# A change to a kernel

A Trainium2 kernel in Tile. Each change is traced through the code before it is run; then its result is given, and at the end why.

## The inputs

From the reference program:

~~~python
D_MODEL = 2048
BATCH = 1
SEQ = 256
DEPTH = 2
DEC_BATCH = 8
DEC_SEQ = 8
PAST_LEN = 2048
PAGE_SIZE = 128
N_MEM = 256
MEM_HEADS = 4
MEM_WIDTH = D_MODEL // 4
MEM_HEAD_DIM = MEM_WIDTH // MEM_HEADS
TOKEN_WIDTH = D_MODEL - MEM_WIDTH
CONV_WIDTH = 3
WINDOW = 128
HEAD_DIM = 64
N_HEADS = TOKEN_WIDTH // HEAD_DIM
N_KV_HEADS = 4
GROUP = N_HEADS // N_KV_HEADS
KV_WIDTH = N_KV_HEADS * HEAD_DIM
D_FF = ((8 * D_MODEL + 3 * 256 - 1) // (3 * 256)) * 256
N_CONV_LAYERS = (DEPTH + 1) // 2
N_ATTN_LAYERS = DEPTH // 2
EPS = 1e-6
kernel_name = "hybrid_conv_swa_sink_memxattn_decoder_step"
_drawn_inputs = setup_inputs
def setup_inputs(seed: int = 0) -> dict:
    key = jax.random.key(seed)
    ks = jax.random.split(key, 24)
    f32 = jnp.float32
    nrm = lambda k, shape, scale: jax.random.normal(k, shape, f32) * scale
    gain = lambda k, shape: 1.0 + 0.01 * jax.random.normal(k, shape, f32)
    d = D_MODEL
    return {
        "x_prompt": nrm(ks[0], (BATCH, SEQ, d), 1.0),
        "x_sample": nrm(ks[1], (DEC_BATCH, DEC_SEQ, d), 1.0),
        "mem_prompt": nrm(ks[2], (BATCH, N_MEM, d), 1.0),
        "state_conv": nrm(ks[3], (N_CONV_LAYERS, DEC_BATCH, CONV_WIDTH - 1, TOKEN_WIDTH), 1.0),
        "cache_win_k": nrm(ks[4], (N_ATTN_LAYERS, DEC_BATCH, WINDOW, N_KV_HEADS, HEAD_DIM), 1.0),
        "cache_win_v": nrm(ks[5], (N_ATTN_LAYERS, DEC_BATCH, WINDOW, N_KV_HEADS, HEAD_DIM), 1.0),
        "cache_mem_k": nrm(ks[6], (DEPTH, DEC_BATCH, N_MEM, MEM_HEADS, MEM_HEAD_DIM), 1.0),
        "cache_mem_v": nrm(ks[7], (DEPTH, DEC_BATCH, N_MEM, MEM_HEADS, MEM_HEAD_DIM), 1.0),
        "norm_mix": gain(ks[8], (DEPTH, d)),
        "norm_mem": gain(ks[9], (DEPTH, d)),
        "w_mem_kv": nrm(ks[10], (DEPTH, d, 2 * MEM_WIDTH), d ** -0.5),
        "norm_ffn": gain(ks[11], (DEPTH, d)),
        "w_gate": nrm(ks[12], (DEPTH, d, D_FF), d ** -0.5),
        "w_up": nrm(ks[13], (DEPTH, d, D_FF), d ** -0.5),
        "w_down": nrm(ks[14], (DEPTH, D_FF, d), D_FF ** -0.5),
        "conv_w_in": nrm(ks[15], (N_CONV_LAYERS, d, 3 * TOKEN_WIDTH + MEM_WIDTH), d ** -0.5),
        "conv_w": nrm(ks[16], (N_CONV_LAYERS, CONV_WIDTH, TOKEN_WIDTH), CONV_WIDTH ** -0.5),
        "conv_w_out": nrm(ks[17], (N_CONV_LAYERS, TOKEN_WIDTH + MEM_WIDTH, d), (TOKEN_WIDTH + MEM_WIDTH) ** -0.5),
        "attn_w_in": nrm(ks[18], (N_ATTN_LAYERS, d, TOKEN_WIDTH + 2 * KV_WIDTH + MEM_WIDTH), d ** -0.5),
        "attn_sinks": nrm(ks[19], (N_ATTN_LAYERS, N_HEADS), 0.5),
        "attn_w_out": nrm(ks[20], (N_ATTN_LAYERS, TOKEN_WIDTH + MEM_WIDTH, d), (TOKEN_WIDTH + MEM_WIDTH) ** -0.5),
        "norm_final": gain(ks[21], (d,)),
    }
def setup_inputs(seed=0):
    import zlib
    import numpy as np
    out = dict(_drawn_inputs(seed))
    spreads = {}
    factors = {'norm_mix': 3.512,
     'norm_mem': 31.459,
     'norm_ffn': 27.669,
     'attn_sinks': 64.0,
     'norm_final': 30.404,
     'cache_mem_k': 4.026,
     'cache_mem_v': 3.916}
    for name, (base, spread) in spreads.items():
        noise = np.random.default_rng([zlib.crc32(name.encode()), seed]).standard_normal(out[name].shape)
        drawn = base * np.exp(spread * noise) if base else spread * noise
        out[name] = __import__('jax').numpy.asarray(drawn.astype(out[name].dtype))
    for name, factor in factors.items():
        out[name] = (out[name] * factor).astype(out[name].dtype)
    return out
~~~

## The kernel

This version passes the check below.

~~~python
from contextlib import ExitStack
import numpy as np
import concourse.bass as bass
import concourse.tile as tile
from concourse import mybir
from concourse._compat import with_exitstack
F32 = mybir.dt.float32
F32R = mybir.dt.float32r
AF = mybir.ActivationFunctionType
ALU = mybir.AluOpType
AX = mybir.AxisListType
PSUM = bass.MemoryType.PSUM
P = 128
D = 2048
KT = D // P
TP = 256
TS = 64
T = TP + TS
NB = 8
NM = 256
MH = 4
TW = 1536
NT = TW // P
DFF = 5632
FT = DFF // P
PARTS = (15, 15, 14)
CH = 8
SUB = 4
EPS = 1e-6
NEG = -3.0e38
MIXED = [NT + h for h in range(MH)] + list(range(NT))
OUT_K = ((MIXED,), (MIXED[:10], MIXED[10:]))
def _stream_order():
    order = []
    for i in (1, 0):
        order += [("w_mem_kv", i, k, n) for k in range(KT) for n in range(MH)]
        order += [("w_mem_kv", i, k, MH + n) for k in range(KT) for n in range(MH)]
    conv_n = [3 * NT + h for h in range(MH)]
    for j in range(NT):
        conv_n += [NT + j, 2 * NT + j, j]
    attn_n = list(range(NT, NT + 8)) + list(range(NT))
    for i in range(2):
        w_in, w_out, ns = (("conv_w_in", "conv_w_out", conv_n), ("attn_w_in", "attn_w_out", attn_n))[i]
        order += [(w_in, 0, k, n) for n in ns for k in range(KT)]
        for ks in OUT_K[i]:
            order += [(w_out, 0, k, n) for n in range(KT) for k in ks]
        f0 = 0
        for np_ in PARTS:
            for j in range(f0, f0 + np_):
                order += [("w_gate", i, k, j) for k in range(KT)]
                order += [("w_up", i, k, j) for k in range(KT)]
            order += [("w_down", i, k, n) for n in range(KT) for k in range(f0, f0 + np_)]
            f0 += np_
    return order
ORDER = _stream_order()
NCH = len(ORDER) // CH
assert NCH * CH == len(ORDER)
HEADS = [(12 * p + t, 12 * p + 6 + t) for p in range(2) for t in range(6)]
@with_exitstack
def decoder_kernel(ctx, tc, I, O):
    nc = tc.nc
    wraw = ctx.enter_context(tc.tile_pool(name="wraw", bufs=4))
    whl = ctx.enter_context(tc.tile_pool(name="whl", bufs=6))
    big = ctx.enter_context(tc.tile_pool(name="big", bufs=1))
    cst = ctx.enter_context(tc.tile_pool(name="cst", bufs=1))
    wk = ctx.enter_context(tc.tile_pool(name="wk", bufs=2))
    sm = ctx.enter_context(tc.tile_pool(name="sm", bufs=4))
    mm = ctx.enter_context(tc.tile_pool(name="mm", bufs=3, space=PSUM))
    at = ctx.enter_context(tc.tile_pool(name="at", bufs=5, space=PSUM))
    dram = ctx.enter_context(tc.tile_pool(name="dram", bufs=1, space=bass.MemoryType.DRAM))
    raws, ready = {}, {}
    state = {"raw": 0, "next": 0, "at": 0, "step": 0, "units": 2}
    behind, due = {}, {}
    def fetch(upto):
        while state["raw"] < min(upto, NCH):
            c = state["raw"]
            raws[c] = wraw.tile([P, CH * P], F32, tag="raw", name=f"raw{c}")
            if c:
                ins = nc.sync.dma_start(raws[c], I["w"][c])
            else:
                nc.sync.dma_start(raws[c][:, :SUB * P], I["w"][c][:, :SUB * P])
                load_memory(0, 1)
                ins = nc.sync.dma_start(raws[c][:, SUB * P:], I["w"][c][:, SUB * P:])
            state["raw"] += 1
            if c in behind:
                with tc.issue_after(ins.ins):
                    behind.pop(c)()
    def prepare(upto):
        while state["next"] < min(upto, NCH * CH // SUB):
            g = state["next"]
            c, o = g * SUB // CH, g * SUB % CH * P
            fetch(c + 1)
            part = raws[c][:, o:o + SUB * P]
            hi = whl.tile([P, SUB * P], F32R, tag="hi", name=f"hi{g}")
            lo = whl.tile([P, SUB * P], F32R, tag="lo", name=f"lo{g}")
            nc.scalar.activation(hi, part, AF.Copy)
            nc.vector.tensor_tensor(lo, part, hi.bitcast(F32), ALU.subtract)
            ready[g] = (hi, lo)
            state["next"] += 1
            if g * SUB % CH == 0 and c in due:
                due.pop(c)()
    AHEAD = 4
    def weights(what, n=1):
        i = state["at"]
        assert ORDER[i][0] == what
        state["at"] = i + n
        g = i // SUB
        prepare(g + AHEAD)
        for old in [k for k in ready if k < g]:
            del ready[old]
        hi, lo = ready[g]
        s = slice((i % SUB) * P, (i % SUB + n) * P)
        return hi[:, s], lo[:, s]
    def load(name, shape, eng=nc.gpsimd):
        t = cst.tile(shape, F32, tag=name, name=name)
        eng.dma_start(t, I[name])
        return t
    ones = cst.tile([P, P], F32, tag="ones", name="ones")
    nc.vector.memset(ones, 1.0)
    eps = cst.tile([P, 1], F32, tag="eps", name="eps")
    nc.vector.memset(eps, EPS)
    gains = load("gains", [P, 7 * KT], nc.scalar)
    mem = big.tile([P, KT, NM], F32, tag="xl", name="mem")
    x = big.tile([P, KT, T], F32, tag="x", name="x")
    cmask = cst.tile([P, 384 + 136 + P + 4], F32, tag="cmask", name="cmask")
    mask_p = cmask[:, 0:384]
    mask_s = cmask[:, 384:520]
    ident = cmask[:, 520:648]
    own4 = cmask[:, 648:652]
    convw = cst.tile([P, NT * 3], F32, tag="convw", name="convw")
    cstate = cst.tile([P, NT, NB, 2], F32, tag="cstate", name="cstate")
    sinkp = cst.tile([P, NT, 2], F32, tag="sinkp", name="sinkp")
    sinks = cst.tile([P, 2], F32, tag="sinks", name="sinks")
    def load_memory(k0, k1):
        nc.sync.dma_start(mem[:, k0:k1], I["memT"][:, k0:k1])
    def load_x(k):
        nc.sync.dma_start(x[:, k:k + 4], I["xT"][:, k:k + 4])
    def load_rest():
        for t, name in ((cmask, "cmask"), (convw, "convw"), (cstate, "cstate"), (sinkp, "sinkp"), (sinks, "sinks")):
            nc.sync.dma_start(t, I[name])
    cached = {}
    def load_cached(i, h, which):
        if h == MH:
            i, h = i + 1, 0
        if i < 2:
            cached[which, i, h] = []
            for g in range(2):
                t = wk.tile([P, 4, NM], F32, tag="ca", name=f"{which}{i}_{h}_{g}", bufs=4)
                nc.sync.dma_start(t, I[which][i, h, :, 4 * g:4 * g + 4])
                cached[which, i, h].append(t)
    behind[0] = lambda: (load_memory(1, 2), load_memory(2, 4))
    for c in range(1, 7):
        behind[c] = lambda c=c: load_memory(2 * c + 2, 2 * c + 4)
    rowsq = cst.tile([P, 5, 2], F32, tag="rowsq", name="rowsq")
    def load_rows(j):
        piece = wk.tile([P, 4, NM], F32, tag="ca", name=f"rows{j}", bufs=4)
        flat = piece.rearrange("p a b -> p (a b)")
        nc.sync.dma_start(flat, I["rows"][j // 2, :, j % 2 * (D // 2):(j % 2 + 1) * (D // 2)])
        def square():
            nc.scalar.activation(flat, flat, AF.Square, accum_out=rowsq[:, j // 2, j % 2:j % 2 + 1])
        return square
    def rows_behind(c, j):
        def issue():
            due[c + 1] = load_rows(j)
        behind[c] = issue
    for j in range(4):
        rows_behind(8 + j, j)
    behind[12] = load_rest
    for c in range(4):
        behind[13 + 2 * c] = lambda c=c: load_x(4 * c)
    for j in range(4, 10):
        rows_behind(18 + 2 * (j - 4) if j < 6 else 16 + j, j)
    behind[29] = lambda: load_cached(0, 0, "cmk")
    behind[31] = lambda: load_cached(0, 0, "cmv")
    behind[NCH // 2] = lambda: nc.sync.dma_start(O["wk_c"], I["cwk"][:, 8:])
    behind[NCH // 2 + 8] = lambda: nc.sync.dma_start(O["wv_c"], I["cwv"][:, 8:])
    def gain(row, k):
        return gains[:, row * KT + k:row * KT + k + 1]
    def split_scaled(hi, lo, src, g):
        nc.scalar.activation(hi, src, AF.Copy, scale=g)
        nc.vector.scalar_tensor_tensor(lo, src, g, hi.bitcast(F32), ALU.mult, ALU.subtract)
    def split(hi, lo, src):
        nc.scalar.activation(hi, src, AF.Copy)
        nc.vector.tensor_tensor(lo, src, hi.bitcast(F32), ALU.subtract)
    class SumSq:
        def __init__(self, n, name):
            self.acc, self.n, self.name = None, n, name
        def add(self, src):
            if self.acc is None:
                self.acc = wk.tile([P, T], F32, tag="acc", name=f"acc_{self.name}", bufs=1)
                nc.gpsimd.tensor_tensor(self.acc[:, :self.n], src, src, ALU.mult)
            else:
                sq = wk.tile([P, T], F32, tag="sq", name=f"sq_{self.name}", bufs=2)
                nc.gpsimd.tensor_tensor(sq[:, :self.n], src, src, ALU.mult)
                nc.gpsimd.tensor_tensor(self.acc[:, :self.n], self.acc[:, :self.n], sq[:, :self.n], ALU.add)
    def rsqrt(out, total, n):
        v = wk.tile([P, T], F32, tag="sq", name="rs_v", bufs=2)[:, :n]
        r = wk.tile([P, T], F32, tag="sq", name="rs_r", bufs=2)[:, :n]
        nc.vector.tensor_scalar(v, total, 1.0 / D, EPS, ALU.mult, ALU.add)
        nc.scalar.activation(r, v, AF.Sqrt)
        nc.vector.reciprocal(r, r)
        nc.vector.tensor_tensor(v, v, r, ALU.mult)
        nc.vector.tensor_tensor(v, v, r, ALU.mult)
        nc.vector.tensor_scalar(v, v, -0.5, 1.5, ALU.mult, ALU.add)
        nc.vector.tensor_tensor(out, r, v, ALU.mult)
    def spread(out, cols, n):
        m = cols.shape[1]
        dg = wk.tile([P, m, P], F32, tag="e", name="dgs", bufs=2)
        nc.vector.tensor_tensor(dg, ident.unsqueeze(1).broadcast_to([P, m, P]), cols.unsqueeze(2).broadcast_to([P, m, P]),
                                ALU.mult)
        ps = at.tile([P, 512], F32, tag="at", name="spread")
        nc.tensor.matmul(ps[:, :n], lhsT=ones, rhs=dg.rearrange("p m q -> p (m q)")[:, :n], start=True, stop=True)
        nc.scalar.activation(out, ps[:, :n], AF.Copy)
    def row_scale(ss):
        n = ss.n
        ps = mm.tile([P, 512], F32, tag="mm", name=f"ss_{ss.name}")
        nc.tensor.matmul(ps[:, :n], lhsT=ones, rhs=ss.acc[:, :n], start=True, stop=True)
        rb = wk.tile([P, T], F32, tag="rb", name=f"rb_{ss.name}", bufs=1)
        rsqrt(rb[:, :n], ps[:, :n], n)
        return rb
    queue, running = [], []
    ROUND = 16
    def step():
        state["step"] += 1
        while queue and len(running) < state["units"]:
            g = queue.pop(0)
            running.append([g, next(g), 0])
        for u in running:
            u[2] += 1
        for kind in range(3):
            for u in list(running):
                wait, at_step, of = u[1]
                if of == kind and u[2] > wait and at_step in (None, state["step"] % ROUND):
                    try:
                        u[1] = next(u[0])
                        u[2] = 0
                    except StopIteration:
                        running.remove(u)
    def finish():
        while queue or running:
            step()
    def product(what, xh, xl, nk, ps, n=T):
        for k in range(nk):
            step()
            hi, lo = weights(what)
            nc.tensor.matmul(ps[:, :n], lhsT=hi, rhs=xh[:, k], start=(k == 0), stop=False)
            nc.tensor.matmul(ps[:, :n], lhsT=hi, rhs=xl[:, k], start=False, stop=False)
            nc.tensor.matmul(ps[:, :n], lhsT=lo, rhs=xh[:, k], start=False, stop=(k == nk - 1))
    def mm_tile(name):
        return mm.tile([P, 512], F32, tag="mm", name=name)
    def at_tile(name):
        return at.tile([P, 512], F32, tag="at", name=name)
    def w320(name, bufs=2, tag=None):
        return wk.tile([P, T], F32, tag=tag or name, name=name, bufs=bufs)
    class Norm:
        def __init__(self, row, name, scale=None):
            self.row = row
            self.ss = None if scale else SumSq(T, name)
            self.scale = scale
            self.h = big.tile([P, KT, T], F32R, tag="xh", name=f"xh_{name}")
            self.l = big.tile([P, KT, T], F32R, tag="xl", name=f"xl_{name}")
            self._rb = None
        def add(self, k):
            split_scaled(self.h[:, k], self.l[:, k], x[:, k], gain(self.row, k))
            if self.ss:
                self.ss.add(x[:, k])
        @property
        def rb(self):
            if self._rb is None:
                self._rb = row_scale(self.ss) if self.ss else self.scale()
            return self._rb
    fetch(1)
    ps = mm_tile("warm")
    for _ in range(8):
        nc.tensor.matmul(ps[:, :P], lhsT=ones, rhs=ones, start=True, stop=True)
    mem_scale = wk.tile([P, T], F32, tag="rb", name="rb_mem", bufs=1)[:, :NM]
    row_col = cst.tile([P, 5], F32, tag="memc", name="row_col")
    mhl = big.tile([P, 2 * KT, NM], F32R, tag="H", name="memhl")
    mh, ml = mhl[:, :KT], mhl[:, KT:]
    kv, kept = {}, {}
    def columns(m0, m1):
        tot = sm.tile([P, 3], F32, tag="rtot", name="rtot", bufs=1)[:, :m1 - m0]
        nc.vector.tensor_tensor(tot, rowsq[:, m0:m1, 0], rowsq[:, m0:m1, 1], ALU.add)
        rsqrt(row_col[:, m0:m1], tot, m1 - m0)
    def first_scale():
        columns(2, 5)
        rb = wk.tile([P, T], F32, tag="rb", name="rb_first", bufs=1)
        spread(rb, row_col[:, 2:5], T)
        return rb
    def keep(i, mkT, mv):
        nc.vector.tensor_tensor(mkT, mkT, mem_scale.unsqueeze(1).broadcast_to([P, MH, NM]), ALU.mult)
        nc.gpsimd.dma_start(O["mk"][i], mkT)
        kept["k"] = dram.tile([P, MH, NM], F32, tag="mkT", name="mkT_kept")
        nc.gpsimd.dma_start(kept["k"], mkT)
        kept["v"] = dram.tile([P, 2, 512], F32, tag="mv", name="mv_kept")
        nc.gpsimd.dma_start(kept["v"], mv)
    for i in (1, 0):
        pk = [at_tile(f"pk{i}_{n}") for n in range(MH)]
        for k in range(KT):
            split_scaled(mh[:, k], ml[:, k], mem[:, k], gain(2 + i, k))
            if not i and k == 2:
                spread(mem_scale, row_col[:, :2], NM)
                keep(1, mkT, mv)
            for n in range(MH):
                hi, lo = weights("w_mem_kv")
                nc.tensor.matmul(pk[n][:, :NM], lhsT=hi, rhs=mh[:, k], start=(k == 0), stop=False)
                nc.tensor.matmul(pk[n][:, :NM], lhsT=hi, rhs=ml[:, k], start=False, stop=False)
                nc.tensor.matmul(pk[n][:, :NM], lhsT=lo, rhs=mh[:, k], start=False, stop=(k == KT - 1))
        mkT = cst.tile([P, MH, NM], F32, tag="mkT", name=f"mkT{i}")
        for n in range(MH):
            if i:
                nc.scalar.activation(mkT[:, n], pk[n][:, :NM], AF.Copy)
            else:
                nc.vector.tensor_tensor(mkT[:, n], pk[n][:, :NM], mem_scale, ALU.mult)
        if not i:
            nc.gpsimd.dma_start(O["mk"][i], mkT)
            norm0 = Norm(0, "mix0", first_scale)
        pv = [mm_tile(f"pv{i}_{m}") for m in range(2)]
        for k in range(KT):
            hi, lo = weights("w_mem_kv", MH)
            for m in range(2):
                s = slice(m * P, (m + 1) * P)
                nc.tensor.matmul(pv[m], lhsT=mh[:, k, s], rhs=hi, start=(k == 0), stop=False)
                nc.tensor.matmul(pv[m], lhsT=mh[:, k, s], rhs=lo, start=False, stop=False)
                nc.tensor.matmul(pv[m], lhsT=ml[:, k, s], rhs=hi, start=False, stop=(k == KT - 1))
            if i and k == 13:
                columns(0, 2)
            if not i:
                norm0.add(k)
        mv = cst.tile([P, 2, 512], F32, tag="mv", name=f"mv{i}")
        for m in range(2):
            nc.vector.tensor_scalar_mul(mv[:, m], pv[m], row_col[:, m:m + 1])
        nc.gpsimd.dma_start(O["mv"][i], mv)
        kv[i] = mkT, mv
    MSCALE = float(P) ** -0.5
    def softmax_rows(ps, name):
        mx = sm.tile([P, 2], F32, tag="c_mx", name=f"mx_{name}")
        nc.vector.tensor_reduce(mx, ps.rearrange("p (b m) -> p b m", b=2), AX.X, ALU.max)
        nm = sm.tile([P, 2], F32, tag="c_nm", name=f"nm_{name}")
        nc.vector.tensor_scalar_mul(nm, mx, -MSCALE)
        e = wk.tile([P, 2, NM], F32, tag="e", name=f"e_{name}", bufs=2)
        tot = sm.tile([P, 2], F32, tag="c_tot", name=f"tot_{name}")
        for b in range(2):
            nc.scalar.activation(e[:, b], ps[:, b * NM:(b + 1) * NM], AF.Exp, bias=nm[:, b:b + 1], scale=MSCALE,
                                 accum_out=tot[:, b:b + 1])
        nc.vector.reciprocal(tot, tot)
        for b in range(2):
            nc.vector.tensor_scalar_mul(e[:, b], e[:, b], tot[:, b:b + 1])
        return e
    def transposed(e, name):
        ps = at_tile(f"pT_{name}")
        for m in range(2):
            for b in range(2):
                nc.tensor.transpose(ps[:, m * NM + b * P:m * NM + (b + 1) * P], e[:, b, m * P:(m + 1) * P], ident)
        pT = wk.tile([P, 2, NM], F32, tag="pT", name=f"pTs_{name}", bufs=2)
        nc.scalar.activation(pT, ps.rearrange("p (m q) -> p m q", m=2), AF.Copy)
        return pT
    def cross_attention(i, h, q, mxh, mxl):
        mkT, mv = kv[i]
        yield 2, 4, 1
        ck = cached.pop(("cmk", i, h))
        sp = at_tile(f"s_{i}_{h}")
        for b in range(2):
            nc.tensor.matmul(sp[:, b * NM:(b + 1) * NM], lhsT=q[:, b * P:(b + 1) * P], rhs=mkT[:, h], start=True, stop=True)
        ep = softmax_rows(sp, f"p{i}_{h}")
        yield -1, None, 2
        ss = at_tile(f"ss_{i}_{h}")
        for b in range(NB):
            c, g = b % 4, b // 4
            nc.tensor.matmul(ss[32 * c:32 * c + 32, g * NM:(g + 1) * NM], lhsT=q[:, TP + 32 * g:TP + 32 * g + 32],
                             rhs=ck[g][:, c], start=True, stop=True)
        load_cached(i, h + 1, "cmk")
        es = softmax_rows(ss, f"s{i}_{h}")
        yield 8, 13, 0
        pT = transposed(ep, f"p{i}_{h}")
        sT = transposed(es, f"s{i}_{h}")
        yield 3, 4, 1
        po = at_tile(f"o_{i}_{h}")
        for m in range(2):
            nc.tensor.matmul(po[:, :TP], lhsT=mv[:, m, h * P:(h + 1) * P], rhs=pT[:, m], start=(m == 0), stop=(m == 1))
        split(mxh[:, h, :TP], mxl[:, h, :TP], po[:, :TP])
        yield -1, None, 2
        cv = cached.pop(("cmv", i, h))
        po = at_tile(f"so_{i}_{h}")
        for g in range(2):
            for m in range(2):
                for c in range(4):
                    nc.tensor.matmul(po[32 * c:32 * c + 32, g * P:(g + 1) * P], lhsT=sT[:, m, g * P + 32 * c:g * P + 32 * c + 32],
                                     rhs=cv[g][:, c, m * P:(m + 1) * P], start=(m == 0), stop=(m == 1))
        load_cached(i, h + 1, "cmv")
        so = wk.tile([P, 2, P], F32, tag="f_u", name=f"so_{i}_{h}", bufs=2)
        nc.vector.tensor_copy(so, po[:, :2 * P].rearrange("p (g d) -> p g d", g=2))
        yield 3, 13, 0
        pt = at_tile(f"soT_{i}_{h}")
        for g in range(2):
            nc.tensor.transpose(pt[:, g * 160:g * 160 + P], so[:, g], ident)
        own = pt[:, :320].rearrange("p (g c y) -> p g c y", g=2, y=40)[:, :, :, :8]
        hs = mxh[:, h, TP:].rearrange("p (g c y) -> p g c y", g=2, y=8)
        ls = mxl[:, h, TP:].rearrange("p (g c y) -> p g c y", g=2, y=8)
        nc.scalar.activation(hs, own, AF.Copy)
        nc.vector.tensor_tensor(ls, own, hs.bitcast(F32), ALU.subtract)
    def residual(n, ps):
        nc.vector.tensor_tensor(x[:, n], x[:, n], ps[:, :T], ALU.add)
    def ffn(i, norm, after):
        f0 = 0
        for pi, npart in enumerate(PARTS):
            hid = big.tile([P, 2 * npart, T], F32R, tag="H", name=f"hid{i}_{pi}")
            hh, hl = hid[:, :npart], hid[:, npart:]
            for j in range(npart):
                pg = mm_tile(f"pg{i}_{f0 + j}")
                product("w_gate", norm.h, norm.l, KT, pg)
                rb = norm.rb
                pu = mm_tile(f"pu{i}_{f0 + j}")
                product("w_up", norm.h, norm.l, KT, pu)
                g = w320("f_g")
                nc.vector.tensor_tensor(g, pg[:, :T], rb, ALU.mult)
                s = w320("f_s")
                nc.scalar.activation(s, g, AF.Silu)
                u = w320("f_u")
                nc.vector.tensor_tensor(u, pu[:, :T], rb, ALU.mult)
                nc.vector.tensor_tensor(s, s, u, ALU.mult)
                split(hh[:, j], hl[:, j], s)
            f0 += npart
            last = f0 == FT
            for n in range(KT):
                pd = mm_tile(f"pd{i}_{pi}_{n}")
                product("w_down", hh, hl, npart, pd)
                residual(n, pd)
                if last:
                    after(n)
    def out_product(what, i, mxh, mxl, norm):
        k0 = 0
        for ks in OUT_K[i]:
            k1 = k0 + len(ks)
            for n in range(KT):
                po = mm_tile(f"po{i}_{n}_{k0}")
                product(what, mxh[:, k0:k1], mxl[:, k0:k1], k1 - k0, po)
                residual(n, po)
                if k1 == KT:
                    norm.add(n)
            finish()
            k0 = k1
    norm = norm0
    mixed = big.tile([P, 2 * KT, T], F32R, tag="H", name="mixed0")
    mxh, mxl = mixed[:, :KT], mixed[:, KT:]
    def scaled(what, norm, name, bufs, tag):
        ps = mm_tile(f"ps_{name}")
        product(what, norm.h, norm.l, KT, ps)
        t = w320(name, bufs, tag)
        nc.vector.tensor_tensor(t, ps[:, :T], norm.rb, ALU.mult)
        return t
    state["step"] = 0
    for h in range(MH):
        q = scaled("conv_w_in", norm, f"cq{h}", 2, "f_s")
        queue.append(cross_attention(0, h, q, mxh, mxl))
    tails = cst.tile([P, NT, 18], F32, tag="tails", name="tails")
    E = 2 + TP
    EW = E + NB * 10
    for j in range(NT):
        c = scaled("conv_w_in", norm, f"c{j}", 2, "f_g")
        u = scaled("conv_w_in", norm, f"u{j}", 2, "f_u")
        cbuf = wk.tile([P, 2, EW], F32, tag="e", name=f"cbuf{j}", bufs=2)
        ext, t = cbuf[:, 0], cbuf[:, 1]
        exs = ext[:, E:].rearrange("p (b y) -> p b y", y=10)
        nc.gpsimd.memset(ext[:, 0:2], 0.0)
        nc.gpsimd.tensor_copy(exs[:, :, 0:2], cstate[:, j])
        nc.vector.tensor_tensor(ext[:, 2:E], c[:, :TP], u[:, :TP], ALU.mult)
        nc.vector.tensor_tensor(exs[:, :, 2:10], c[:, TP:].rearrange("p (b y) -> p b y", y=8),
                                u[:, TP:].rearrange("p (b y) -> p b y", y=8), ALU.mult)
        n = EW - 2
        nc.scalar.activation(t[:, :n], ext[:, 0:n], AF.Copy, scale=convw[:, 3 * j:3 * j + 1])
        nc.vector.scalar_tensor_tensor(t[:, :n], ext[:, 1:1 + n], convw[:, 3 * j + 1:3 * j + 2], t[:, :n], ALU.mult, ALU.add)
        nc.vector.scalar_tensor_tensor(t[:, :n], ext[:, 2:2 + n], convw[:, 3 * j + 2:3 * j + 3], t[:, :n], ALU.mult, ALU.add)
        nc.gpsimd.tensor_copy(tails[:, j, 0:2], ext[:, TP:E])
        nc.gpsimd.tensor_copy(tails[:, j, 2:18].rearrange("p (b y) -> p b y", y=2), exs[:, :, 8:10])
        b = scaled("conv_w_in", norm, f"b{j}", 2, "f_s")
        nc.vector.tensor_tensor(b[:, :TP], b[:, :TP], t[:, :TP], ALU.mult)
        bs = b[:, TP:].rearrange("p (b y) -> p b y", y=8)
        nc.vector.tensor_tensor(bs, bs, t[:, E:EW].rearrange("p (b y) -> p b y", y=10)[:, :, 0:8], ALU.mult)
        split(mxh[:, MH + j], mxl[:, MH + j], b)
    finish()
    nc.gpsimd.dma_start(O["tails"], tails)
    kv[1] = (cst.tile([P, MH, NM], F32, tag="mkT", name="mkT_again"), cst.tile([P, 2, 512], F32, tag="mv", name="mv_again"))
    nc.gpsimd.dma_start(kv[1][0], kept["k"])
    nc.gpsimd.dma_start(kv[1][1], kept["v"])
    fnorm = Norm(4, "ffn0")
    out_product("conv_w_out", 0, mxh, mxl, fnorm)
    norm = None
    def after0(n):
        nonlocal norm
        if n == 0:
            norm = Norm(1, "mix1")
        norm.add(n)
    ffn(0, fnorm, after0)
    mixed = big.tile([P, 2 * KT, T], F32R, tag="H", name="mixed1")
    mxh, mxl = mixed[:, :KT], mixed[:, KT:]
    state["step"] = 0
    kT = wk.tile([P, 2, T], F32, tag="kT", name="kT", bufs=1)
    vT = [w320(f"vT{p}", 2, "f_u") for p in range(2)]
    for dst in ([kT[:, 0], kT[:, 1]], vT):
        for p in range(2):
            ps = mm_tile(f"kv{p}")
            product("attn_w_in", norm.h, norm.l, KT, ps)
            nc.vector.tensor_tensor(dst[p], ps[:, :T], norm.rb, ALU.mult)
    nc.gpsimd.dma_start(O["kT"], kT[:, :, P:])
    for p in range(2):
        nc.gpsimd.dma_start(O["vT"][:, p], vT[p][:, P:])
    vr = wk.tile([P, 4, 2 * P], F32, tag="vr", name="vr", bufs=1)
    for z, (c, n) in enumerate(((0, P), (P, P), (TP, 32), (TP + 32, 32))):
        ps = at_tile(f"vr{z}")
        for p in range(2):
            nc.tensor.transpose(ps[:n, p * P:(p + 1) * P], vT[p][:, c:c + n], ident)
        nc.scalar.activation(vr[:n, z], ps[:n, :2 * P], AF.Copy)
    for h in range(MH):
        q = scaled("attn_w_in", norm, f"aq{h}", 2, "f_s")
        queue.append(cross_attention(1, h, q, mxh, mxl))
    WSCALE = 64.0 ** -0.5
    HV = (slice(0, 64), slice(64, 128))
    def prompt_attention(p, t, q):
        tt = 6 * p + t
        yield 2, 4, 2
        s = wk.tile([P, 2, 384], F32, tag="e", name=f"s{tt}", bufs=2)
        for hf in range(2):
            ps = at_tile(f"as{tt}_{hf}")
            nc.tensor.matmul(ps[:, 0:P], lhsT=q[HV[hf], 0:P], rhs=kT[HV[hf], p, 0:P], start=True, stop=True)
            nc.tensor.matmul(ps[:, P:384], lhsT=q[HV[hf], P:TP], rhs=kT[HV[hf], p, 0:TP], start=True, stop=True)
            nc.vector.scalar_tensor_tensor(s[:, hf], ps[:, :384], WSCALE, mask_p, ALU.mult, ALU.add)
        mx = sm.tile([P, 2, 2], F32, tag="a_mx", name=f"amx{tt}")
        nc.vector.tensor_reduce(mx[:, :, 0], s[:, :, 0:P], AX.X, ALU.max)
        nc.vector.tensor_reduce(mx[:, :, 1], s[:, :, P:], AX.X, ALU.max)
        snk = sinkp[:, tt].unsqueeze(2).broadcast_to([P, 2, 2])
        nc.vector.tensor_tensor(mx, mx, snk, ALU.max)
        es = sm.tile([P, 2, 2], F32, tag="a_es", name=f"aes{tt}")
        nc.vector.tensor_tensor(es, snk, mx, ALU.subtract)
        nc.vector.tensor_scalar_mul(mx, mx, -1.0)
        tot = sm.tile([P, 2, 2], F32, tag="a_tot", name=f"atot{tt}")
        for hf in range(2):
            for blk, c in ((0, slice(0, P)), (1, slice(P, 384))):
                nc.scalar.activation(s[:, hf, c], s[:, hf, c], AF.Exp, bias=mx[:, hf, blk:blk + 1],
                                     accum_out=tot[:, hf, blk:blk + 1])
        nc.scalar.activation(es, es, AF.Exp)
        nc.vector.tensor_tensor(tot, tot, es, ALU.add)
        nc.vector.reciprocal(tot, tot)
        for hf in range(2):
            for blk, c in ((0, slice(0, P)), (1, slice(P, 384))):
                if hf:
                    nc.vector.tensor_scalar_mul(s[:, hf, c], s[:, hf, c], tot[:, hf, blk:blk + 1])
                else:
                    nc.scalar.activation(s[:, hf, c], s[:, hf, c], AF.Copy, scale=tot[:, hf, blk:blk + 1])
        yield 8, 4, 0
        pT = wk.tile([P, 2, 384], F32, tag="pT", name=f"apT{tt}", bufs=2)
        for hf in range(2):
            ps = at_tile(f"apT{tt}_{hf}")
            for z in range(3):
                nc.tensor.transpose(ps[:, z * P:(z + 1) * P], s[:, hf, z * P:(z + 1) * P], ident)
            if hf:
                nc.vector.tensor_copy(pT[:, hf], ps[:, :384])
            else:
                nc.scalar.activation(pT[:, hf], ps[:, :384], AF.Copy)
        yield 8, 4, 2
        po = at_tile(f"ao{tt}")
        for hf in range(2):
            g = slice(p * P + hf * 64, p * P + hf * 64 + 64)
            nc.tensor.matmul(po[HV[hf], 0:TP], lhsT=vr[:, 0, g], rhs=pT[:, hf, 0:TP], start=True, stop=False)
            nc.tensor.matmul(po[HV[hf], P:TP], lhsT=vr[:, 1, g], rhs=pT[:, hf, TP:384], start=False, stop=True)
        split(mxh[:, MH + tt, :TP], mxl[:, MH + tt, :TP], po[:, :TP])
    SW = P + 8
    def sample_attention(p, u, qS, wkc, wvc):
        yield 2, 10, 2
        s = wk.tile([P, 4, SW], F32, tag="e", name=f"bs{p}_{u}", bufs=2)
        for z in range(2):
            ps = at_tile(f"bs{p}_{u}_{z}")
            for y in range(2):
                b = 4 * u + 2 * z + y
                for hf in range(2):
                    o = ps[HV[hf], y * SW:(y + 1) * SW]
                    nc.tensor.matmul(o, lhsT=qS[HV[hf], b], rhs=wkc[HV[hf], b], start=True, stop=True)
            nc.vector.scalar_tensor_tensor(s[:, 2 * z:2 * z + 2], ps[:, :2 * SW].rearrange("p (y k) -> p y k", y=2), WSCALE,
                                           mask_s.unsqueeze(1).broadcast_to([P, 2, SW]), ALU.mult, ALU.add)
        mx = sm.tile([P, 4], F32, tag="b_mx", name=f"bmx{p}_{u}", bufs=2)
        nc.vector.tensor_reduce(mx, s, AX.X, ALU.max)
        nc.vector.tensor_scalar_max(mx, mx, sinks[:, p:p + 1])
        es = sm.tile([P, 4], F32, tag="b_es", name=f"bes{p}_{u}", bufs=2)
        nc.scalar.activation(es, mx, AF.Exp, bias=sinks[:, p:p + 1], scale=-1.0)
        nc.vector.tensor_scalar_mul(mx, mx, -1.0)
        tot = sm.tile([P, 4], F32, tag="b_tot", name=f"btot{p}_{u}", bufs=2)
        for y in range(4):
            nc.scalar.activation(s[:, y], s[:, y], AF.Exp, bias=mx[:, y:y + 1], accum_out=tot[:, y:y + 1])
        nc.vector.tensor_tensor(tot, tot, es, ALU.add)
        nc.vector.reciprocal(tot, tot)
        nc.vector.tensor_tensor(s, s, tot.unsqueeze(2).broadcast_to([P, 4, SW]), ALU.mult)
        sn = wk.tile([P, 4, 8], F32, tag="b_sn", name=f"bsn{p}_{u}", bufs=1)
        nc.vector.tensor_copy(sn, s[:, :, P:])
        yield 8, 10, 0
        pcn = wk.tile([P, 2, 4, 2, 48], F32, tag="pT", name=f"bpc{p}_{u}", bufs=2)
        pc, pn = pcn[:, 0], pcn[:32, 1]
        ps = at_tile(f"bpc{p}_{u}")
        pq = at_tile(f"bpn{p}_{u}")
        nc.tensor.transpose(pq[:32, :P], sn.rearrange("p b y -> p (b y)"), ident)
        for y in range(4):
            nc.tensor.transpose(ps[:, y * P:(y + 1) * P], s[:, y, 0:P], ident)
        for y in range(4):
            nc.vector.tensor_scalar_mul(pn[:, y], pq[:32, :P].rearrange("p (h r) -> p h r", h=2)[:, :, :48], own4[:32, y:y + 1])
        nc.scalar.activation(pc, ps.rearrange("p (y h r) -> p y h r", y=4, h=2)[:, :, :, :48], AF.Copy)
        yield 3, None, 2
        po = at_tile(f"bo{p}_{u}")
        for y in range(4):
            nc.tensor.matmul(po[:, y * 96:(y + 1) * 96], lhsT=wvc[:, 4 * u + y], rhs=pc[:, y].rearrange("p h r -> p (h r)"),
                             start=(y == 0), stop=False, skip_group_check=True)
        nc.tensor.matmul(po[:, :384], lhsT=vr[:32, 2 + u, p * P:(p + 1) * P], rhs=pn.rearrange("p y h r -> p (y h r)"),
                         start=False, stop=True, skip_group_check=True)
        c = slice(TP + 32 * u, TP + 32 * u + 32)
        out = po[:, :384].rearrange("p (b h r) -> p b h r", b=4, h=2)
        for hf in range(2):
            src = out[HV[hf], :, hf].rearrange("p b (t y) -> p b t y", t=6)
            hs = mxh[HV[hf], MH + 6 * p:MH + 6 * p + 6, c].rearrange("p t (b y) -> p b t y", y=8)
            ls = mxl[HV[hf], MH + 6 * p:MH + 6 * p + 6, c].rearrange("p t (b y) -> p b t y", y=8)
            nc.scalar.activation(hs, src, AF.Copy)
            nc.vector.tensor_tensor(ls, src, hs.bitcast(F32), ALU.subtract)
    state["units"] = 5
    for p in range(2):
        qS = wk.tile([P, NB, 64], F32, tag="qS", name=f"qS{p}", bufs=2)
        nc.gpsimd.memset(qS[:, :, 48:], 0.0)
        for t in range(6):
            ps = mm_tile(f"q{p}_{t}")
            product("attn_w_in", norm.h, norm.l, KT, ps)
            q = wk.tile([P, TP], F32, tag="f_g", name=f"qT{p}_{t}", bufs=2)
            nc.vector.tensor_tensor(q, ps[:, :TP], norm.rb[:, :TP], ALU.mult)
            nc.vector.tensor_tensor(qS[:, :, 8 * t:8 * t + 8], ps[:, TP:T].rearrange("p (b y) -> p b y", y=8),
                                    norm.rb[:, TP:].rearrange("p (b y) -> p b y", y=8), ALU.mult)
            queue.append(prompt_attention(p, t, q))
            if t == 3:
                wkc = wk.tile([P, NB, SW], F32, tag="ca", name=f"wkc{p}", bufs=4)
                nc.sync.dma_start(wkc[:, :, :P], I["cwkT"][p])
                nc.gpsimd.tensor_copy(wkc[:, :, P:], kT[:, p, TP:].rearrange("p (b y) -> p b y", y=8))
                wvc = wk.tile([P, NB, P], F32, tag="ca", name=f"wvc{p}", bufs=4)
                nc.sync.dma_start(wvc, I["cwvp"][p])
        for u in range(2):
            queue.append(sample_attention(p, u, qS, wkc, wvc))
    fnorm = Norm(5, "ffn1")
    out_product("attn_w_out", 1, mxh, mxl, fnorm)
    fin = SumSq(T, "fin")
    rr = sm.tile([P, 3], F32, tag="rr", name="rr", bufs=1)
    nc.vector.memset(rr, 0.0)
    last = wk.tile([P, T], F32, tag="sq", name="sq_last", bufs=2)
    parts = []
    def after1(n):
        if n < KT - 1:
            fin.add(x[:, n])
            ins = nc.scalar.activation(x[:, n], x[:, n], AF.Copy, scale=gain(6, n))
            if n == KT // 2:
                with tc.issue_after(ins.ins):
                    nc.scalar.activation(rr, rr, AF.Sqrt)
        else:
            nc.scalar.activation(last, x[:, n], AF.Square)
            nc.vector.tensor_scalar_mul(x[:, n], x[:, n], gain(6, n))
    ffn(1, fnorm, after1)
    ps = at_tile("fin")
    for src in (fin.acc, last):
        for m, c in enumerate((0, P, T - P)):
            nc.tensor.matmul(ps[:, 2 * m:2 * m + 2], lhsT=src[:, c:c + P], rhs=ones[:, :2], start=(src is not last and m == 0),
                             stop=(src is last and m == 2), skip_group_check=True)
    tot = ps[:, 0:6].rearrange("p (m z) -> p m z", z=2)[:, :, 0]
    v = sm.tile([P, 3], F32, tag="fin_v", name="fin_v", bufs=1)
    a = sm.tile([P, 3], F32, tag="fin_a", name="fin_a", bufs=1)
    nc.scalar.activation(rr, tot, AF.Sqrt, bias=eps, scale=1.0 / D)
    nc.vector.tensor_scalar(v, tot, 1.0 / D, EPS, ALU.mult, ALU.add)
    nc.vector.reciprocal(rr, rr)
    nc.vector.scalar_tensor_tensor(a, v, -0.5, rr, ALU.mult, ALU.mult)
    nc.vector.tensor_tensor(a, a, rr, ALU.mult)
    nc.vector.scalar_tensor_tensor(rr, a, 1.5, rr, ALU.add, ALU.mult)
    dg = wk.tile([P, 3, P], F32, tag="e", name="dg", bufs=2)
    nc.vector.tensor_tensor(dg, ident.unsqueeze(1).broadcast_to([P, 3, P]), rr.unsqueeze(2).broadcast_to([P, 3, P]), ALU.mult)
    pb = at_tile("fin_b")
    nc.tensor.matmul(pb[:, :TP], lhsT=ones, rhs=dg[:, :2].rearrange("p m q -> p (m q)"), start=True, stop=False,
                     skip_group_check=True)
    nc.tensor.matmul(pb[:, TP:T], lhsT=ones, rhs=dg[:, 2, TS:], start=False, stop=True, skip_group_check=True)
    n0 = 0
    for z, nn in enumerate((1, 2, 3, 3, 3, 2, 2)):
        xs = x[:, n0:n0 + nn]
        nc.vector.tensor_tensor(xs, xs, pb[:, :T].unsqueeze(1).broadcast_to([P, nn, T]), ALU.mult)
        (nc.scalar if z % 2 else nc.sync).dma_start(O["y"][:, n0:n0 + nn], xs)
        n0 += nn
def _tiles(w):
    k, n = w.shape
    return w.reshape(k // P, P, n // P, P).transpose(0, 2, 1, 3)
def kernel(**inputs):
    import concourse.bacc as bacc
    from concourse.bass_utils import run_bass_kernel_spmd
    a = {k: np.asarray(v) for k, v in inputs.items()}
    cols = np.concatenate([np.r_[64 * h:64 * h + 64] for pair in HEADS for h in pair])
    aw = a["attn_w_in"]
    aw = np.concatenate([aw[:, :, cols], aw[:, :, TW:]], axis=2)
    ao = a["attn_w_out"]
    ao = np.concatenate([ao[:, cols], ao[:, TW:]], axis=1)
    by = dict(a, attn_w_in=aw, attn_w_out=ao)
    tiles = {}
    w = np.empty((NCH, P, CH, P), np.float32)
    for i, (name, layer, k, n) in enumerate(ORDER):
        if (name, layer) not in tiles:
            tiles[name, layer] = _tiles(by[name][layer])
        w[i // CH, :, i % CH] = tiles[name, layer][k, n]
    def featT(m):
        return np.ascontiguousarray(m.T.reshape(-1, P, m.shape[0]).transpose(1, 0, 2))
    x_all = np.concatenate([a["x_prompt"][0], a["x_sample"].reshape(TS, D)], axis=0)
    g = np.concatenate([a["norm_mix"], a["norm_mem"], a["norm_ffn"], a["norm_final"][None]], axis=0)
    gains = np.ascontiguousarray(g.reshape(7, KT, P).transpose(2, 0, 1)).reshape(P, 7 * KT)
    convw = np.ascontiguousarray(a["conv_w"][0].reshape(3, NT, P).transpose(2, 1, 0)).reshape(P, 3 * NT)
    cstate = np.ascontiguousarray(a["state_conv"][0].reshape(NB, 2, NT, P).transpose(3, 2, 0, 1))
    order = np.array(HEADS)
    sk = a["attn_sinks"][0]
    sinkp = np.ascontiguousarray(np.broadcast_to(sk[order][None], (P, NT, 2)))
    sinks = np.zeros((P, 2), np.float32)
    for p in range(2):
        for hf in range(2):
            sinks[64 * hf:64 * hf + 48, p] = np.repeat(sk[order[6 * p:6 * p + 6, hf]], 8)
    cmk = np.ascontiguousarray(a["cache_mem_k"].transpose(0, 3, 4, 1, 2))
    cmv = np.ascontiguousarray(a["cache_mem_v"].reshape(2, NB, 2, P, MH, P).transpose(0, 4, 3, 1, 2, 5)).reshape(2, MH, P, NB, NM)
    cwk = np.ascontiguousarray(a["cache_win_k"][0].reshape(NB, P, 256))
    cwv = np.ascontiguousarray(a["cache_win_v"][0].reshape(NB, P, 256))
    cwkT = np.ascontiguousarray(cwk.reshape(NB, P, 2, P).transpose(2, 3, 0, 1))
    cwvp = np.ascontiguousarray(cwv.reshape(NB, P, 2, P).transpose(2, 1, 0, 3))
    r = np.arange(P)[:, None]
    c = np.arange(P)[None, :]
    own = np.where(c <= r, 0.0, NEG)
    prev = np.where(c > r, 0.0, NEG)
    cached = np.where(c > r % 8, 0.0, NEG)
    new = np.where(c[:, :8] <= r % 8, 0.0, NEG)
    own4 = np.where(c[:, :4] == r // 8, 1.0, 0.0)
    cmask = np.concatenate([own, prev, own, cached, new, np.eye(P), own4], axis=1).astype(np.float32)
    rows = np.zeros((5, P, D), np.float32)
    rows[:2] = a["mem_prompt"][0].reshape(2, P, D)
    rows[2:].reshape(3 * P, D)[:T] = x_all
    arrays = dict(w=w.reshape(NCH, P, CH * P), rows=rows, memT=featT(a["mem_prompt"][0]), xT=featT(x_all), gains=gains, convw=convw,
                  cstate=cstate, sinkp=sinkp, sinks=sinks, cmk=cmk, cmv=cmv, cwk=cwk, cwv=cwv, cwkT=cwkT, cwvp=cwvp,
                  cmask=cmask)
    outs = dict(y=(P, KT, T), mk=(2, P, MH, NM), mv=(2, P, 2, 512), tails=(P, NT, 18), kT=(P, 2, T - P), vT=(P, 2, T - P),
                wk_c=(NB, 120, 256), wv_c=(NB, 120, 256))
    nc = bacc.Bacc("TRN2", target_bir_lowering=False, num_devices=1)
    I = {k: nc.dram_tensor(f"in_{k}", v.shape, F32, kind="ExternalInput").ap() for k, v in arrays.items()}
    O = {k: nc.dram_tensor(f"out_{k}", s, F32, kind="ExternalOutput").ap() for k, s in outs.items()}
    with tile.TileContext(nc) as tc:
        decoder_kernel(tc, I, O)
    res = run_bass_kernel_spmd(nc, [{f"in_{k}": v for k, v in arrays.items()}], core_ids=[0]).results[0]
    o = {k: np.asarray(res[f"out_{k}"]) for k in outs}
    y = o["y"].transpose(2, 1, 0).reshape(T, D)
    mk = o["mk"].transpose(0, 3, 2, 1)
    mv = o["mv"].transpose(0, 2, 1, 3).reshape(2, NM, MH, P)
    tails = o["tails"].transpose(2, 1, 0).reshape(18, TW)
    kvT = [o[n].transpose(2, 1, 0).reshape(T - P, 4, 64) for n in ("kT", "vT")]
    win_p = [m[:P][None, None] for m in kvT]
    win_s = [np.concatenate([o[n].reshape(NB, 120, 4, 64), m[P:].reshape(NB, 8, 4, 64)], axis=1)[None]
             for n, m in zip(("wk_c", "wv_c"), kvT)]
    out = (y[:TP][None], y[TP:].reshape(NB, 8, D), tails[:2][None, None], tails[2:].reshape(1, NB, 2, TW),
           win_p[0], win_p[1], win_s[0], win_s[1], mk[:, None], mv[:, None])
    return tuple(np.ascontiguousarray(m) for m in out)
~~~

## The check

Each version is built for the chip and then run in the instruction-level simulator with its race detector on. The run must end, and the outputs must be finite and agree with the reference within bounds. A version can fail by a data race, a semaphore race, a deadlock, NaN or inf, wrong values, a read of memory that it has not written, or a refusal by the build. The simulator fills memory that was never written with NaN and refuses most reads of bytes that still belong to an earlier tile. Tile gives a tile its slot at its first write; tiles of one tag take their slots in the order in which the code first writes them, while other ready work may be reordered; a deadlock over slots is found when the kernel is built. The race detector takes semaphore waits and drains, with what follows from them, as order. Queue order serves between TensorE's matmuls and transposes, except in the row-tile case below; on another engine it does not order a compute instruction's write after an earlier compute instruction's read, whatever the distance. It also counts as data races, when nothing orders them, two engines on one PSUM bank and 32-partition quadrant, reads included; two matmuls from different row tiles of one tiling mode into one bank and quadrant; and two Pool instructions in which different Q7 cores both read or both write the same 16 partitions, the cores being counted from each operand's start partition. A wait on an engine's compute instruction covers its earlier compute instructions. Most reads of SBUF or PSUM bytes last written under another tensor's name are refused, padding included.

## Change 1, to the kernel above

~~~diff
--- before.py
+++ after.py
@@ -657,8 +657,8 @@
     ffn(1, fnorm, after1)
     ps = at_tile("fin")
     for src in (fin.acc, last):
-        for m, c in enumerate((0, P, T - P)):
-            nc.tensor.matmul(ps[:, 2 * m:2 * m + 2], lhsT=src[:, c:c + P], rhs=ones[:, :2], start=(src is not last and m == 0),
+        for m, (c, n) in enumerate(((0, P), (P, P), (TP, TS))):
+            nc.tensor.matmul(ps[:n, 2 * m:2 * m + 2], lhsT=src[:, c:c + n], rhs=ones[:, :2], start=(src is not last and m == 0),
                              stop=(src is last and m == 2), skip_group_check=True)
     tot = ps[:, 0:6].rearrange("p (m z) -> p m z", z=2)[:, :, 0]
     v = sm.tile([P, 3], F32, tag="fin_v", name="fin_v", bufs=1)
@@ -669,18 +669,24 @@
     nc.vector.scalar_tensor_tensor(a, v, -0.5, rr, ALU.mult, ALU.mult)
     nc.vector.tensor_tensor(a, a, rr, ALU.mult)
     nc.vector.scalar_tensor_tensor(rr, a, 1.5, rr, ALU.add, ALU.mult)
-    dg = wk.tile([P, 3, P], F32, tag="e", name="dg", bufs=2)
-    nc.vector.tensor_tensor(dg, ident.unsqueeze(1).broadcast_to([P, 3, P]), rr.unsqueeze(2).broadcast_to([P, 3, P]), ALU.mult)
-    pb = at_tile("fin_b")
-    nc.tensor.matmul(pb[:, :TP], lhsT=ones, rhs=dg[:, :2].rearrange("p m q -> p (m q)"), start=True, stop=False,
-                     skip_group_check=True)
-    nc.tensor.matmul(pb[:, TP:T], lhsT=ones, rhs=dg[:, 2, TS:], start=False, stop=True, skip_group_check=True)
-    n0 = 0
-    for z, nn in enumerate((1, 2, 3, 3, 3, 2, 2)):
-        xs = x[:, n0:n0 + nn]
-        nc.vector.tensor_tensor(xs, xs, pb[:, :T].unsqueeze(1).broadcast_to([P, nn, T]), ALU.mult)
-        (nc.scalar if z % 2 else nc.sync).dma_start(O["y"][:, n0:n0 + nn], xs)
-        n0 += nn
+    yst = big.tile([P, 2, D], F32, tag="xh", name="yst")
+    ysm = big.tile([P, 1, D], F32, tag="xl", name="ysm")
+    pieces = [(m, c) for m in range(3) for c in range(4)]
+    for z, (m, c) in enumerate(pieces):
+        r0, n = ((0, P), (P, P), (TP, TS))[m]
+        bank = (mm_tile if z % 8 in (4, 5, 6) else at_tile)(f"yT{z}")
+        for j in range(4):
+            nc.tensor.transpose(bank[:n, j * P:(j + 1) * P], x[:, 4 * c + j, r0:r0 + n], ident)
+        out = (yst[:, m] if m < 2 else ysm[:, 0])[:n, c * 512:(c + 1) * 512]
+        if z % 2:
+            nc.scalar.activation(out, bank[:n], AF.Copy, scale=rr[:n, m:m + 1])
+        else:
+            nc.vector.tensor_scalar_mul(out, bank[:n], rr[:n, m:m + 1])
+        if z < 2:
+            nc.sync.dma_start(O["y"][r0:r0 + n, c * 512:(c + 1) * 512], out)
+        elif z % 2:
+            both = (yst[:, m] if m < 2 else ysm[:, 0])[:n, (c - 1) * 512:(c + 1) * 512]
+            nc.sync.dma_start(O["y"][r0:r0 + n, (c - 1) * 512:(c + 1) * 512], both)
 def _tiles(w):
     k, n = w.shape
     return w.reshape(k // P, P, n // P, P).transpose(0, 2, 1, 3)
@@ -734,7 +740,7 @@
     arrays = dict(w=w.reshape(NCH, P, CH * P), rows=rows, memT=featT(a["mem_prompt"][0]), xT=featT(x_all), gains=gains, convw=convw,
                   cstate=cstate, sinkp=sinkp, sinks=sinks, cmk=cmk, cmv=cmv, cwk=cwk, cwv=cwv, cwkT=cwkT, cwvp=cwvp,
                   cmask=cmask)
-    outs = dict(y=(P, KT, T), mk=(2, P, MH, NM), mv=(2, P, 2, 512), tails=(P, NT, 18), kT=(P, 2, T - P), vT=(P, 2, T - P),
+    outs = dict(y=(T, D), mk=(2, P, MH, NM), mv=(2, P, 2, 512), tails=(P, NT, 18), kT=(P, 2, T - P), vT=(P, 2, T - P),
                 wk_c=(NB, 120, 256), wv_c=(NB, 120, 256))
     nc = bacc.Bacc("TRN2", target_bir_lowering=False, num_devices=1)
     I = {k: nc.dram_tensor(f"in_{k}", v.shape, F32, kind="ExternalInput").ap() for k, v in arrays.items()}
@@ -743,7 +749,7 @@
         decoder_kernel(tc, I, O)
     res = run_bass_kernel_spmd(nc, [{f"in_{k}": v for k, v in arrays.items()}], core_ids=[0]).results[0]
     o = {k: np.asarray(res[f"out_{k}"]) for k in outs}
-    y = o["y"].transpose(2, 1, 0).reshape(T, D)
+    y = o["y"]
     mk = o["mk"].transpose(0, 3, 2, 1)
     mv = o["mv"].transpose(0, 2, 1, 3).reshape(2, NM, MH, P)
     tails = o["tails"].transpose(2, 1, 0).reshape(18, TW)
~~~

### Trace

1. The hunks, in order.
- Hunk 1: the sum-of-squares matmuls into the PSUM tile `fin` (tag `at`) now use blocks (0,128), (128,128), (256,64) and write `ps[:n, 2m:2m+2]`. The third block was (192,128) on all 128 partitions.
- Hunk 2a: `dg`, `pb`, their two matmuls, the in-place scaling of `x` and its DMAs are removed.
- Hunk 2b: new `yst` [128,2,2048] F32 on tag `xh` and `ysm` [128,1,2048] F32 on tag `xl`; twelve pieces, each a PSUM tile (tag `mm` or `at`), four transposes of `x`, a scaled copy on VectorE or ScalarE with `rr[:n, m:m+1]`, and DMAs on the sync queue.
- Hunk 3: output `y` becomes (320, 2048).
- Hunk 4: the host reads `y` without a transpose.

2. Hunk 1, the writes by hand. `lhsT=src[:, c:c + n]` has K = 128 and M = n; `rhs=ones[:, :2]` has N = 2.
- `fin.acc`, m=0: partitions 0-127, columns 0:2, start=True.
- `fin.acc`, m=1: partitions 0-127, columns 2:4, no start.
- `fin.acc`, m=2: `src[:, 256:320]`, partitions 0-63, columns 4:6, no start.
- `last`, m=0, 1, 2: the same three regions again, stop on the last.
The shapes agree, M = 64 matching `ps[:64]`.

3. Does the accumulation still hold on the written regions? The Trainium skill, "PSUM — Partial Sum Buffer", states that the first matmul of a group clears the written-bits, not the data, over the whole bank on the quadrants it writes, and that a later matmul without that flag overwrites where the bit is clear and adds where it is set. The m=0 matmul covers all four quadrants. So m=1 and m=2 of `fin.acc` overwrite, and the three of `last` add. Sums for tokens 256-319 land on partitions 0-63 of column 4, and they are right.

4. Who writes partitions 64-127 of columns 4:6 of `fin`? Before the change the block at `T - P` = 192 wrote all 128 partitions. After it, both m=2 matmuls stop at partition 63, which is a quadrant edge, so quadrants 2 and 3 get nothing in those columns. No memset of `ps` stands between `ps = at_tile("fin")` and its readers. Those 64 × 2 words are never written under the name `fin`.

5. Who reads them? The line `tot = ps[:, 0:6].rearrange("p (m z) -> p m z", z=2)[:, :, 0]` is unchanged: 128 partitions, columns 0, 2 and 4. Two instructions take it whole:
- `nc.scalar.activation(rr, tot, AF.Sqrt, bias=eps, scale=1.0 / D)`
- `nc.vector.tensor_scalar(v, tot, 1.0 / D, EPS, ALU.mult, ALU.add)`
Both read column 4 on partitions 64-127. Neither is sliced by `n`; the slice `rr[:n, m:m + 1]` appears only later, in the piece loop.

6. What do those bytes hold? Tag `at` has five slots, and far more than five tiles pass through it earlier: `pk1_0`..`pk1_3` and `pk0_0`..`pk0_3` write `[:, :NM]` on all partitions, and the attention tiles follow. Whichever slot `fin` gets, column 4 of partitions 64-127 was last written under an earlier tile's name, or never. The check refuses most reads of bytes that still belong to an earlier tile. That the resulting `rr[64:, 2]` is never used does not help, since the read itself is refused, and it happens on every schedule.

7. Could the build refuse before the run? Space first. Tag `xh` is sized by [128,16,320] F32R = 20480 bytes per partition; `yst` needs 2 × 2048 × 4 = 16384. Tag `xl` is also 20480 (`mem` needs 16384); `ysm` needs 8192. Neither tag grows. PSUM stays at 3 + 5 = 8 banks, as no new tag appears.

8. Slots in SBUF. `big` has one slot per tag. `yst` waits for `xh_ffn1` and `ysm` for `xl_ffn1`; their last readers are the gate and up products of the third part of `ffn(1, ...)`, which depend on nothing in the tail. Both are free by the first write.

9. Slots in PSUM. `z % 8 in (4, 5, 6)` sends z = 4, 5, 6 to `mm`; z = 0, 1, 2, 3, 7, 8, 9, 10, 11 go to `at`. `fin` is first written before `yT0`, so `fin` and `yT0`..`yT3` fill the five slots. `yT7` needs a release: `fin` is released once the Sqrt and `v` have read it, and these need only the six matmuls, which come earlier in the code. `yT8` needs one of `yT0`..`yT3` released, which needs `rr`, again dependent only on `fin`, and `yst`. The three `mm` tiles follow the `pd` tiles, released by `residual`. No cycle forms.

10. Operands. Each transpose reads `x[:, 4c+j, r0:r0+n]` ([128, n], F32, SBUF) and writes `bank[:n, j*128:(j+1)*128]`; for n = 64 the output is [64,128]. The form is TensorE writing F32 to PSUM from partition 0, with input partitions 128 matching `ident`. The copies read one PSUM tensor and a per-partition scalar `rr[:n, m:m+1]` from SBUF, all starting at partition 0, and write F32 to SBUF. The DMAs move SBUF to DRAM without a cast. Nothing here breaks an engine rule.

11. Bank reads in the piece loop. z=0: m=0, c=0, four transposes fill `bank[:128, 0:512]`, VectorE reads it. z=5: m=1, c=1, ScalarE reads a full `mm` bank. z=11: m=2, c=3, writes and reads `bank[:64]` only. Every read here is covered, and each bank has one reading engine, ordered after the transposes by Tile's dependency on the tile.

12. Output DMAs. z=0 and z=1 send columns 0:512 and 512:1024 of rows 0-127; z=3 sends 1024:2048. z=5 (c=1) and z=7 (c=3) send both halves of rows 128-255; z=9 and z=11 those of rows 256-319. Each `both` slice was written by pieces z-1 and z. All 320 × 2048 elements are sent once.

13. Values and the removed block. Feature index is (4c+j) × 128 + partition, which equals column c × 512 + j × 128 + q of the output, so the host's plain `y` is right. The gain is applied to `x` in `after1`, and `rr[t, m]` matches token r0 + t. The new code reads none of the removed block's `dg`, `pb` and in-place scaled `x`; the transposes get their own dependency on the `after1` writes of `x`.

14. Weighing. The build should go through (steps 7 to 10), and the piece loop, DMAs and layout are sound. One fault is certain on every schedule: `tot` spans partitions 64-127 of column 4 of `fin`, which the narrowed m=2 matmuls no longer write. The forecast is that the run stops at the Sqrt activation or the `v` instruction with a read of PSUM bytes that belong to an earlier tile. A NaN from those bytes would come only after that read and ranks below it.

Verdict before the run: it reads memory that it has not written, or goes out of bounds (chance of passing: 5 in 100).

### Result

The version read memory that it had not written, or went out of bounds.

~~~text
RuntimeError: Attempt to read data for psum tensor fin_28877 (id: 539) accessed memory that's potentially conflicting with
  - bpc1_1_18101 (line 252, id: 368)
~~~

## Trying a fix

Steps 4 to 6 found it: `fin_28877` (id 539) is read where the slot still belongs to `bpc1_1_18101` (id 368, line 252), sample attention's PSUM tile. Partitions 64-127 of column 4 need finite values written under `fin`; one memset serves both readers and keeps the narrowed matmuls.

~~~diff
--- before.py
+++ after.py
@@ -661,4 +661,5 @@
             nc.tensor.matmul(ps[:n, 2 * m:2 * m + 2], lhsT=src[:, c:c + n], rhs=ones[:, :2], start=(src is not last and m == 0),
                              stop=(src is last and m == 2), skip_group_check=True)
+    nc.vector.memset(ps[TS:, 4:6], 1.0)
     tot = ps[:, 0:6].rearrange("p (m z) -> p m z", z=2)[:, :, 0]
     v = sm.tile([P, 3], F32, tag="fin_v", name="fin_v", bufs=1)
~~~

The memset writes 64 partitions by columns 4:6, the only part of `tot` that the six matmuls leave out, so both readers find bytes of `fin`. The value 1.0 stays finite through Sqrt and reciprocal, and `rr[64:, 2]` reaches no output. VectorE now writes a bank that TensorE wrote; Tile orders the two engines on it. No tile or slot is added. The remaining risk is a second fault in the twelve-piece loop, which this run never reached. Chance of passing: 90 in 100.

The patched version passed the check.

The run confirms the cause; the patched version was not run on a chip. The memset cures the refused read: it gives the unwritten words a value under `fin` and keeps every line of the change. By the code no output depends on that value. It adds one VectorE step between the matmuls and the Sqrt.

The forecast's "this run never reached" is not shown: the transposes into `yT0` wait for `x` and `ident`, not `rr`, so some may have run. Of the columns 4:6 that the memset writes, only column 4 is part of `tot`; column 5 is never read.

## Why change 1 failed

The check decides it: most reads of bytes last written under another tensor's name are refused, the Sqrt activation's and the `v` instruction's among them, whether or not the value is used later. In the original kernel the block at `T - P` wrote all 128 partitions and so protected `tot`.

On a chip the stale words would reach only `rr`, `v` and `a` on partitions 64-127 of their third column, which `rr[:n, m:m + 1]` with n = 64 never reads; by the code only the checker objects (not run).

The trace in hindsight. The forecast was right. Steps 4 and 5 decided it. Step 6 left open whether those bytes were an earlier tile's "or never" written; the message settles it as an earlier tile's. That the build ended and the run reached the read agrees with steps 7 to 9, which expected no refusal by the build. The patched version leaves the piece loop untouched and passed in the simulator, which agrees with steps 10 to 13. The trace named no second fault, and none showed.

To carry over. When the writes to a tile are narrowed, check every later read of that tile against the bytes still written under its name, including unchanged lines whose extra values are never used afterwards.
